# A change to a kernel

A Trainium2 kernel in Tile for eight cores. Each change is traced through the code before it is run; then its result is given, and at the end why.

## The inputs

From the reference program:

~~~python
D_MODEL = 1024
BATCH = 1
SEQ = 512
DEPTH = 2
EXPAND = 2
BRANCH = EXPAND * D_MODEL
N_HEADS = 16
QK_HALF = 64
V_DIM = 2 * QK_HALF
QK_WIDTH = N_HEADS * 2 * QK_HALF
N_MIXERS = 2
CHUNK = 128
SGU_GROUPS = 16
SGU_GROUP_DIM = BRANCH // SGU_GROUPS
N_BUCKETS = 32
MAX_DISTANCE = 128
Q_BLOCK = 128
EPS = 1e-6
N_ATTN = (DEPTH + 1) // 2
N_SGU = DEPTH // 2
kernel_name = "hybrid_diffattn_chunked_sgu"
_drawn_inputs = setup_float32
def setup_float32(seed: int = 0) -> dict:
    key = jax.random.key(0)
    ks = jax.random.split(key, 17)
    f32 = jnp.float32
    n = lambda k, shape, s: jax.random.normal(k, shape, f32) * s
    return {
        "x": n(ks[0], (BATCH, SEQ, D_MODEL), 1.0),
        "rel_bias": n(ks[1], (N_BUCKETS, N_HEADS), 0.5),
        "attn_norm": 1.0 + n(ks[2], (N_ATTN, D_MODEL), 0.02),
        "attn_w_in": n(ks[3], (N_ATTN, D_MODEL, 2 * QK_WIDTH + 2 * BRANCH), D_MODEL ** -0.5),
        "attn_lam_q1": n(ks[4], (N_ATTN, QK_HALF), 0.1),
        "attn_lam_k1": n(ks[5], (N_ATTN, QK_HALF), 0.1),
        "attn_lam_q2": n(ks[6], (N_ATTN, QK_HALF), 0.1),
        "attn_lam_k2": n(ks[7], (N_ATTN, QK_HALF), 0.1),
        "attn_subln": 1.0 + n(ks[8], (N_ATTN, V_DIM), 0.02),
        "attn_w_out": n(ks[9], (N_ATTN, BRANCH, D_MODEL), BRANCH ** -0.5),
        "sgu_norm": 1.0 + n(ks[10], (N_SGU, D_MODEL), 0.02),
        "sgu_w_in": n(ks[11], (N_SGU, D_MODEL, 3 * BRANCH), D_MODEL ** -0.5),
        "sgu_v_norm": 1.0 + n(ks[12], (N_SGU, BRANCH), 0.02),
        "sgu_w_s": n(ks[13], (N_SGU, SGU_GROUPS, CHUNK, CHUNK), CHUNK ** -0.5),
        "sgu_b_s": 1.0 + n(ks[14], (N_SGU, SGU_GROUPS, CHUNK), 0.02),
        "sgu_w_out": n(ks[15], (N_SGU, BRANCH, D_MODEL), BRANCH ** -0.5),
        "final_norm": 1.0 + n(ks[16], (D_MODEL,), 0.02),
    }
def setup_float32(seed=0):
    import zlib
    import numpy as np
    out = dict(_drawn_inputs(seed))
    spreads = {}
    factors = {'attn_lam_k1': 3.421,
     'attn_lam_q2': 3.625,
     'attn_subln': 5.257,
     'sgu_norm': 3.438,
     'sgu_v_norm': 8.0,
     'sgu_b_s': 6.214,
     'final_norm': 2.856}
    for name, (base, spread) in spreads.items():
        noise = np.random.default_rng([zlib.crc32(name.encode()), seed]).standard_normal(out[name].shape)
        drawn = base * np.exp(spread * noise) if base else spread * noise
        out[name] = __import__('jax').numpy.asarray(drawn.astype(out[name].dtype))
    for name, factor in factors.items():
        out[name] = (out[name] * factor).astype(out[name].dtype)
    return out
def setup_inputs():
    return {k: jnp.asarray(v).astype(jnp.bfloat16) for k, v in setup_float32(0).items()}
~~~

## The kernel

This version passes the check below. Lines that stand in the diff are not repeated here, as marked.

~~~python
import math
import numpy as np
import concourse.bass as bass
from concourse import mybir
AF = mybir.ActivationFunctionType
OP = mybir.AluOpType
AX = mybir.AxisListType
BF = mybir.dt.bfloat16
F32 = mybir.dt.float32
CORE = ("core_a", "core_b", "hbm")
ALL = [list(range(8))]
EPS = 1e-6
def input_shard_spec():
    return {
        "rel_bias": (None, CORE),
        "sgu_v_norm": (None, CORE),
        "sgu_w_s": (None, CORE, None, None),
        "sgu_b_s": (None, CORE, None),
    }
def _bucket(n):
    if n < 16:
        return n
    big = 16 + int(np.float32(np.log(np.float32(n) / np.float32(16))) / np.float32(math.log(8.0)) * np.float32(16))
    return min(big, 31)
def kernel(tc, ins, outs):
    nc = tc.nc
    V, S, G, T, SP = nc.vector, nc.scalar, nc.gpsimd, nc.tensor, nc.sync
    import ml_dtypes
    cst = np.zeros((128, 384), np.float32)
    cst[:, 0:128] = np.eye(128)
    cst[:, 128:256] = np.eye(128)[::-1]
    cst[:, 256:384] = np.triu(np.ones((128, 128)))
    oh = np.zeros((33, 640), np.float32)
    for j in range(640):
        n = 511 - j
        if n >= 0:
            oh[_bucket(n), j] = 1.0
        else:
            oh[32, j] = 1.0
    cst_d = nc.inline_tensor(cst.astype(ml_dtypes.bfloat16), name="cst_tab")
    oh_d = nc.inline_tensor(oh.astype(ml_dtypes.bfloat16), name="oh_tab")
    rb_d = nc.dram_tensor("rb_scratch", [2, 640], BF)
    I32 = mybir.dt.int32
    lam_init = 0.8 - 0.6 * math.exp(0.0)
    with tc.sbuf_pool(name="sb", bufs=1) as sb, tc.sbuf_pool(name="wk", bufs=3) as wk, \
# ... lines 46 to 60 stand in the diff
                s = next(sem)
                inc = cc.remote_dma_broadcast_einops(dst[:], src, remote_sem=s, rearrange="R p (S f) -> S p R f")
                cc.wait_inc(s, inc, acquire=[dst[:]])
            def ag(dst, src, pat="R p f -> S p R f"):
                s = next(sem)
                inc = cc.remote_dma_broadcast_einops(dst[:], src, remote_sem=s, repeat=pat)
                cc.wait_inc(s, inc, acquire=[dst[:]])
            def after(d, other):
                tc.add_manual_dep(d.ins, other.ins.name, mybir.DependencyInfo(
                    mybir.DependencyClass.Sync, mybir.DependencyReason.DATA), reason="keep the link free")
            xs = t("xs", [128, 4, 1024])
            C = t("C", [128, 384])
            ident, Jm, triT = C[:, 0:128], C[:, 128:256], C[:, 256:384]
            ohs = t("ohs", [33, 640])
            tab = t("tab", [33, 2])
# ... lines 76 to 296 stand in the diff
            V.tensor_reduce(ls[:], lp[:], AX.X, OP.add)
# ... lines 298 to 426 stand in the diff
            wod = ins["attn_w_out"][0].rearrange("(r h p) d -> p r h d", p=128, h=2)
            bulk = []
            def blk(out, in_, gate_on=None):
                d = SP.dma_start(out=out, in_=in_)
                if len(bulk) >= 2:
                    after(d, bulk[-2])
                if gate_on is not None:
                    after(d, gate_on)
                bulk.append(d)
            for h in range(2):
                for q in range(4):
                    blk(woh[h][:, q * 2:q * 2 + 2, :], wod[:, q * 2:q * 2 + 2, h, :])
            wsr = t("wsr", [128, 2, 128])
            SP.dma_start(out=wsr[:], in_=ins["sgu_w_s"][0].rearrange("g t s -> t g s"))
            bsr = t("bsr", [1, 256])
            SP.dma_start(out=bsr[:], in_=ins["sgu_b_s"][:, :, :].rearrange("o g t -> o (g t)"))
            si = ins["sgu_w_in"][0].rearrange("(k p) (s c) -> p k s c", p=128, c=256)
            w2 = t("w2", [128, 3, 8, 256])
            for s in (1, 2, 0):
# ... lines 446 to 452 stand in the diff
                    acc = ps("acc", [128, 256])
                    for o in range(4):
                        oc = hf * 4 + o
                        for r in range(8):
                            T.matmul(acc[:, o * 64:(o + 1) * 64], wt[h][:, r, oc * 128:(oc + 1) * 128], act[:, r, :],
                                     start=(r == 0), stop=(r == 7))
                    evac(hf, acc)
            xT = t("xT", [128, 512])
            xp = ps("xp", [128, 512], BF)
# ... lines 462 to 475 stand in the diff
            x1p = t("x1p", [128, 512], F32)
            x1 = t("x1", [128, 512], F32)
            def half(x, hf):
                return x[:, hf * 256:hf * 256 + 256]
# ... lines 480 to 534 stand in the diff
                V.scalar_tensor_tensor(m[:], th[:], 1.0, gp[:], OP.add, OP.mult)
                return m
            def u_(g, evac):
# ... lines 538 to 544 stand in the diff
                yp = ps("yps", [128, 4, 128])
                for b in range(4):
                    T.matmul(yp[:, b, :], vr[:, b, g * 128:(g + 1) * 128], wT[:, g, :], start=True, stop=True)
                yb = t(f"yb{g}", [128, 4, 128])
                V.scalar_tensor_tensor(yb[:], yp[:], gv[:, g:g + 1],
                                       bB[:, g * 128:(g + 1) * 128].unsqueeze(1).broadcast_to([128, 4, 128]),
                                       OP.mult, OP.add)
                return yb[:].rearrange("p b f -> p (b f)")
            mA = gate2(0)
            um = t("um", [128, 512])
# ... lines 555 to 567 stand in the diff
            yb1 = mix(1)
            ym = t("ym", [128, 512])
            V.tensor_tensor(ym[:], yb1, mB[:], OP.mult)
            u_(1, lambda hf, up: V.tensor_tensor(half(zT[1], hf), up[:], half(ym, hf), OP.mult))
            a2a(zA[1], zT[1][:])
            x2p = x1p
            x2 = xg
            sq2, x2g = sq, t("x2g", [128, 512])
            outproj(wph, zA[0], 0, lambda hf, acc: V.tensor_tensor(half(x2p, hf), acc[:], half(x1, hf), OP.add))
            warm(8)
            def ev3(hf, acc):
                V.tensor_tensor(half(x2, hf), acc[:], half(x2p, hf), OP.add)
                S.activation(half(sq2, hf), half(x2, hf), AF.Square)
                V.tensor_tensor(half(x2g, hf), half(x2, hf), half(Gff, hf), OP.mult)
            outproj(wph, zA[1], 1, ev3)
            sp2 = ps("sp2", [64, 1])
            fps = []
            for hf in range(2):
                fp = ps("fp", [64, 512], BF)
                fps.append(fp)
                for k in range(4):
                    kk = hf * 4 + k
                    T.transpose(fp[:, k * 128:(k + 1) * 128], x2g[:, kk * 64:(kk + 1) * 64], ident)
                for k in range(4):
# ... lines 592 to 600 stand in the diff
            ag(fin_all, fin[:])
            SP.dma_start(out=outs[0][0].rearrange("(r p) d -> p r d", p=64), in_=fin_all[:])
~~~

## The check

Each version is built for the chip and then run in the instruction-level simulator with its race detector on. The run must end, and the outputs must be finite and agree with the reference within bounds. A version can fail by a data race, a semaphore race, a deadlock, NaN or inf, wrong values, a read of memory that it has not written, or a refusal by the build. The simulator fills memory that was never written with NaN and refuses most reads of bytes that still belong to an earlier tile. Tile gives a tile its slot at its first write; tiles of one tag take their slots in the order in which the code first writes them, while other ready work may be reordered; a deadlock over slots is found when the kernel is built. The race detector takes semaphore waits and drains, with what follows from them, as order. Queue order serves between TensorE's matmuls and transposes, except in the row-tile case below; on another engine it does not order a compute instruction's write after an earlier compute instruction's read, whatever the distance. It also counts as data races, when nothing orders them, two engines on one PSUM bank and 32-partition quadrant, reads included; two matmuls from different row tiles of one tiling mode into one bank and quadrant; and two Pool instructions in which different Q7 cores both read or both write the same 16 partitions, the cores being counted from each operand's start partition. A wait on an engine's compute instruction covers its earlier compute instructions. Most reads of SBUF or PSUM bytes last written under another tensor's name are refused, padding included.

## Change 1, to the kernel above

~~~diff
--- before.py
+++ after.py
@@ -46,15 +46,16 @@
          tc.psum_pool(name="ps", bufs=8) as psp:
         def t(name, shape, dt=BF):
             return sb.tile(shape, dt, name=name)
-        def ps(name, shape, dt=F32):
-            return psp.tile(shape, dt, name=name, tag="P")
+        def ps(name, shape, dt=F32, tag="P"):
+            return psp.tile(shape, dt, name=name, tag=tag, bufs={"P": 3, "S": 3, "O": 2}[tag])
         yA = [t(f"yA{h}", [128, 8, 64]) for h in range(2)]
         hA = [t(f"hA{i}", [128, 4, 8, 64]) for i in range(2)]
         vss = t("vss", [128, 8, 4], F32)
+        R2 = t("R2", [128, 8, 64])
         zA = [t(f"zA{h}", [128, 8, 64]) for h in range(2)]
         fin_all = t("fin_all", [64, 8, 1024])
-        shared = [*yA, *hA, vss, *zA, fin_all]
-        with tc.collective(replica_groups=ALL, shared_outs=[s[:] for s in shared], sems=8) as cc, \
+        shared = [*yA, *hA, R2, vss, *zA, fin_all]
+        with tc.collective(replica_groups=ALL, shared_outs=[s[:] for s in shared], sems=9) as cc, \
                 tc.manual_schedule():
             sem = iter(cc.sems)
             def a2a(dst, src):
@@ -76,221 +77,202 @@
             grow = t("grow", [27, 128])
             lv = t("lv", [1, 4, 64])
             warmt = t("warmt", [128, 128])
-            jkt = t("jkt", [128, 512])
+            jkt = t("jkt", [128, 1024])
+            dex = t("dex", [128, 1], F32)
+            dsq = t("dsq", [128, 1], F32)
             V.memset(warmt[:], 0.0)
             V.memset(tab[32:33, :], -1e30)
-            for i in range(4):
+            SP.dma_start(out=C[:], in_=cst_d[:])
+            for i in range(3):
                 S.dma_start(out=xs[:, i, :], in_=ins["x"][0, i * 128:(i + 1) * 128, :])
-            SP.dma_start(out=C[:], in_=cst_d[:])
+            S.activation(dex[:], warmt[:, 0:1], AF.Tanh)
             SP.dma_start(out=ohs[:], in_=oh_d[:])
             SP.dma_start(out=tab[0:32, :], in_=ins["rel_bias"][:, :])
             pid = SP.partition_id()
             G.dma_start(out=grow[0:8, :], in_=ins["attn_norm"][0].rearrange("(k p) -> k p", p=128))
             for i, nm_ in enumerate(["attn_lam_q1", "attn_lam_q2", "attn_lam_k1", "attn_lam_k2"]):
                 G.dma_start(out=lv[:, i, :], in_=ins[nm_][:, :])
-            G.dma_start(out=grow[8:16, :], in_=ins["sgu_norm"][0].rearrange("(k p) -> k p", p=128))
-            G.dma_start(out=grow[16:24, :], in_=ins["final_norm"].rearrange("(k p) -> k p", p=128))
-            G.dma_start(out=grow[24:25, :], in_=ins["attn_subln"][:, :])
-            G.dma_start(out=grow[25:27, :], in_=ins["sgu_v_norm"][0].rearrange("(k p) -> k p", p=128))
             ones = t("ones", [128, 128])
             G.memset(ones[:], 1.0)
             onef = t("onef", [128, 128], F32)
             G.memset(onef[:], 1.0)
             epst = t("epst", [128, 1], F32)
             G.memset(epst[:], EPS)
-            dsq = t("dsq", [128, 1], F32)
-            S.activation(dsq[:], warmt[:, 0:1], AF.Sqrt)
             wi = ins["attn_w_in"][0].rearrange("(k p) (s c) -> p k s c", p=128, c=256)
             w = sb.tile([128, 4, 8, 256], BF, name="w", tag="w")
             def load_w(s, a, b):
                 return SP.dma_start(out=w[:, s, a:b, :], in_=wi[:, a:b, bass.ds(pid + 8 * s, 1), :])
             load_w(0, 0, 4)
             load_w(0, 4, 8)
+            SP.dma_start(out=xs[:, 3, :], in_=ins["x"][0, 384:512, :])
             load_w(1, 0, 8)
+            load_w(2, 0, 8)
+            load_w(3, 0, 8)
             def warm(n):
                 wt_ = ps("warm", [128, 128])
                 for _ in range(n):
                     T.matmul(wt_[:], warmt[:], warmt[:], start=True, stop=True)
-            warm(26)
+            warm(24)
             rsb = t("rsb", [2, 640])
             gc = t("gc", [128, 27], F32)
             Gp = t("Gp", [128, 2, 512])
             Gb = t("Gb", [128, 2, 512])
             hT = t("hT", [128, 8, 512])
             ss = t("ss", [128, 4], F32)
-            def load_block(i):
+            rs = t("rs", [128, 4], F32)
+            dR = t("dR", [128, 4, 128], F32)
+            def load_block(i, act=True):
+                if not act:
+                    S.activation(jkt[:], xs[:, i, :], AF.Square, scale=1.0 / 32, accum_out=ss[:, i:i + 1])
                 for hf in range(2):
-                    tp = ps("tp", [128, 4, 128], BF)
+                    tp = ps("tp", [128, 4, 128], BF, tag="PS"[hf])
                     for k in range(4):
                         T.transpose(tp[:, k, :], xs[:, i, (hf * 4 + k) * 128:(hf * 4 + k + 1) * 128], ident)
                     dst = hT[:, hf * 4:hf * 4 + 4, i * 128:(i + 1) * 128]
-                    if hf == 0:
+                    if hf == 0 or not act:
                         V.tensor_copy(dst, tp[:])
                     else:
                         S.activation(dst, tp[:], AF.Copy)
-            def gram(i):
-                gr = ps("gr", [128, 128])
+                if act:
+                    S.activation(jkt[:], xs[:, i, :], AF.Square, scale=1.0 / 32, accum_out=ss[:, i:i + 1])
+            def gfold(r):
                 for k in range(8):
-                    blk = hT[:, k, i * 128:(i + 1) * 128]
-                    T.matmul(gr[:], blk, blk, start=(k == 0), stop=(k == 7))
-                V.scalar_tensor_tensor(jkt[:, 0:128], gr[:], 1.0, ident, OP.mult, OP.mult, accum_out=ss[:, i:i + 1])
+                    V.tensor_scalar(hT[:, k, r:r + 256], hT[:, k, r:r + 256], gc[:, k:k + 1], None, OP.mult)
+            def rstd(i):
+                G.tensor_scalar(rs[:, i:i + 1], ss[:, i:i + 1], EPS, -0.5, OP.add, OP.pow)
+                V.tensor_scalar(dR[:, i, :], ident, rs[:, i:i + 1], None, OP.mult)
             load_block(0)
+            load_block(1)
+            gps = ps("gps", [128, 8], BF, tag="O")
+            T.transpose(gps[:], grow[0:8, :], ident[0:8, 0:8])
+            V.tensor_copy(gc[:, 0:8], gps[:])
             for a, b in ((0, 512), (512, 640)):
-                rp = ps("rp", [2, 512])
+                rp = ps("rp", [2, 512], tag="O")
                 T.matmul(rp[:, 0:b - a], tab[:, :], ohs[:, a:b], start=True, stop=True)
                 S.activation(rsb[:, a:b], rp[:, 0:b - a], AF.Copy)
-            SP.dma_start(out=rb_d[:, :], in_=rsb[:])
-            load_w(2, 0, 8)
-            SP.dma_start(out=Gp[:], in_=bass.AP(rb_d, 0, [[1, 128], [640, 2], [1, 512]]))
-            load_w(3, 0, 8)
-            load_block(1)
-            gram(0)
-            gps = ps("gps", [128, 8], BF)
-            T.transpose(gps[:], grow[0:8, :], ident[0:8, 0:8])
-            V.tensor_copy(gc[:, 0:8], gps[:])
+            G.dma_start(out=rb_d[:, :], in_=rsb[:])
+            G.dma_start(out=Gp[:], in_=bass.AP(rb_d, 0, [[1, 128], [640, 2], [1, 512]]))
+            gfold(0)
             load_block(2)
-            gram(1)
-            load_block(3)
-            gram(2)
-            gram(3)
-            for k in range(4):
-                V.tensor_scalar(hT[:, k, :], hT[:, k, :], gc[:, k:k + 1], None, OP.mult)
-            ms = t("ms", [128, 4], F32)
-            sd = t("sd", [128, 4], F32)
-            rs = t("rs", [128, 4], F32)
-            S.activation(sd[:], ss[:], AF.Sqrt, scale=1.0 / 1024, bias=epst[:])
-            for k in range(4, 6):
-                V.tensor_scalar(hT[:, k, :], hT[:, k, :], gc[:, k:k + 1], None, OP.mult)
-            V.reciprocal(rs[:], sd[:])
-            for k in range(6, 8):
-                V.tensor_scalar(hT[:, k, :], hT[:, k, :], gc[:, k:k + 1], None, OP.mult)
-            dR = t("dR", [128, 4, 128], F32)
-            V.tensor_tensor(dR[:], ident.unsqueeze(1).broadcast_to([128, 4, 128]),
-                            rs[:].unsqueeze(2).broadcast_to([128, 4, 128]), OP.mult)
-            dex = t("dex", [128, 1], F32)
-            S.activation(dex[:], sd[:, 0:1], AF.Tanh)
+            G.dma_start(out=grow[8:16, :], in_=ins["sgu_norm"][0].rearrange("(k p) -> k p", p=128))
+            G.dma_start(out=grow[16:24, :], in_=ins["final_norm"].rearrange("(k p) -> k p", p=128))
+            G.dma_start(out=grow[24:25, :], in_=ins["attn_subln"][:, :])
+            G.dma_start(out=grow[25:27, :], in_=ins["sgu_v_norm"][0].rearrange("(k p) -> k p", p=128))
             qT = [t(f"qT{h}", [128, 512]) for h in range(2)]
             kT = [t(f"kT{h}", [128, 512]) for h in range(2)]
             vs = t("vs", [128, 4, 256])
             sg = t("sg", [128, 4, 256])
             R = t("R", [128, 512], F32)
-            def proj(s, h):
+            pq = [ps("pj", [128, 512]) for h in range(2)]
+            def qproj(r, kh):
+                for h in range(2):
+                    for k in range(kh * 4, kh * 4 + 4):
+                        T.matmul(pq[h][:, r:r + 256], w[:, 0, k, h * 128:(h + 1) * 128], hT[:, k, r:r + 256],
+                                 start=(k == 0), stop=(k == 7))
+            def kproj(h):
                 pj = ps("pj", [128, 512])
                 for k in range(8):
-                    T.matmul(pj[:], w[:, s, k, h * 128:(h + 1) * 128], hT[:, k, :], start=(k == 0), stop=(k == 7))
+                    T.matmul(pj[:], w[:, 1, k, h * 128:(h + 1) * 128], hT[:, k, :], start=(k == 0), stop=(k == 7))
                 return pj
-            def proj_evac(s, h, pj):
-                if s == 0:
-                    V.scalar_tensor_tensor(qT[h][:], pj[:], 0.125, R[:], OP.mult, OP.mult)
-                else:
-                    V.tensor_tensor(kT[h][:], pj[:], R[:], OP.mult)
+            def qe(h):
+                V.scalar_tensor_tensor(qT[h][:], pq[h][:], 0.125, R[:], OP.mult, OP.mult)
+            def ke(h, pj):
+                V.tensor_tensor(kT[h][:], pj[:], R[:], OP.mult)
             def proj_v(b):
                 pj = ps("pjv", [128, 256])
                 for k in range(8):
                     T.matmul(pj[:], hT[:, k, b * 128:(b + 1) * 128], w[:, 2, k, :], start=(k == 0), stop=(k == 7))
                 S.activation(vs[:, b, :], pj[:], AF.Copy, scale=rs[:, b:b + 1])
-            def proj_g(b):
+            def gate(b):
                 pj = ps("pjg", [128, 256])
                 for k in range(8):
                     T.matmul(pj[:], hT[:, k, b * 128:(b + 1) * 128], w[:, 3, k, :], start=(k == 0), stop=(k == 7))
-                return pj
-            def gate(b, pj):
                 th = wk.tile([128, 256], F32, name="th", bufs=2)
                 S.activation(th[:], pj[:], AF.Tanh, scale=hrs[:, b:b + 1])
                 V.scalar_tensor_tensor(sg[:, b, :], th[:], 1.0, pj[:], OP.add, OP.mult)
             nm = t("nm", [128, 2, 4, 2], F32)
             ll = t("ll", [128, 2, 4, 2], F32)
             rl = t("rl", [128, 2, 4], F32)
-            cf = t("cf", [128, 2, 4], F32)
-            Ps, dgs, sSs, pts, aTs, ops = {}, {}, {}, {}, {}, {}
-            def SC(h, i):
-                n = (i + 1) * 128
-                for f in range(2):
-                    sp = ps("sp", [128, 512])
-                    lo, hi = 64 * f, 64 * f + 64
-                    T.matmul(sp[:, 0:n], qT[h][lo:hi, i * 128:(i + 1) * 128], kT[h][lo:hi, 0:n], start=True, stop=True)
-                    sS = wk.tile([128, 512], F32, name="sS", bufs=4)
-                    sSs[h, i, f] = (sS, sp)
-            def MX(h, i):
-                n = (i + 1) * 128
-                for f in range(2):
-                    sS, sp = sSs[h, i, f]
-                    V.tensor_tensor_reduce(sS[:, 0:n], sp[:, 0:n], Gb[:, h, 512 - n:512], -1.0, 3e38, OP.add, OP.min,
-                                           nm[:, h, i, f:f + 1])
-            def EX(h, i):
+            Ps, dgs, pts, aTs, ops = {}, {}, {}, {}, {}
+            def SM(h, i):
                 n = (i + 1) * 128
                 P = wk.tile([128, 2, 512], BF, name="P", bufs=4)
                 Ps[h, i] = P
+                sps_ = []
                 for f in range(2):
-                    sS, _ = sSs[h, i, f]
+                    sp = ps("sp", [128, 512], tag="S")
+                    lo, hi = 64 * f, 64 * f + 64
+                    T.matmul(sp[:, 0:n], qT[h][lo:hi, i * 128:(i + 1) * 128], kT[h][lo:hi, 0:n], start=True, stop=True)
+                    sps_.append(sp)
+                for f in range(2):
+                    sS = wk.tile([128, 512], F32, name="sS", bufs=4)
+                    V.tensor_tensor_reduce(sS[:, 0:n], sps_[f][:, 0:n], Gb[:, h, 512 - n:512], -1.0, 3e38, OP.add, OP.min,
+                                           nm[:, h, i, f:f + 1])
                     S.activation(P[:, f, 0:n], sS[:, 0:n], AF.Exp, scale=-1.0, bias=nm[:, h, i, f:f + 1],
                                  accum_out=ll[:, h, i, f:f + 1])
-            def CF(h, i):
-                V.reciprocal(rl[:, h, i:i + 1], ll[:, h, i, 1:2])
-                V.scalar_tensor_tensor(cf[:, h, i:i + 1], ll[:, h, i, 0:1], nlam[:], rl[:, h, i:i + 1], OP.mult, OP.mult)
+            def CF(h, i, eng):
+                l1, l2 = ll[:, h, i, 0:1], ll[:, h, i, 1:2]
                 dg = wk.tile([128, 128], BF, name="dg", bufs=4)
-                V.tensor_scalar(dg[:], ident, cf[:, h, i:i + 1], None, OP.mult)
+                if eng is V:
+                    V.reciprocal(rl[:, h, i:i + 1], l2)
+                else:
+                    G.tensor_scalar(rl[:, h, i:i + 1], l2, 0.0, -1.0, OP.add, OP.pow)
+                eng.tensor_scalar(dg[:], idn[:], rl[:, h, i:i + 1], l1, OP.mult, OP.mult)
+                G.tensor_scalar(B1[:, h, i:i + 1], l1, l1, ems[:, i:i + 1], OP.mult, OP.mult)
                 dgs[h, i] = dg
-            def PT(h, i):
+            def PT(h, i, eng):
+                n = (i + 1) * 128
                 P, dg = Ps[h, i], dgs[h, i]
                 pt = ps("pt", [128, 512])
                 for j in range(i + 1):
                     T.matmul(pt[:, j * 128:(j + 1) * 128], P[:, 0, j * 128:(j + 1) * 128], ident, start=True, stop=False)
                     T.matmul(pt[:, j * 128:(j + 1) * 128], P[:, 1, j * 128:(j + 1) * 128], dg[:], start=False, stop=True)
-                pts[h, i] = pt
-            def EV(h, i, act):
-                n = (i + 1) * 128
                 aT = wk.tile([128, 512], BF, name="aT", bufs=4)
-                if act:
-                    S.activation(aT[:, 0:n], pts[h, i][:, 0:n], AF.Copy)
+                if eng is S:
+                    S.activation(aT[:, 0:n], pt[:, 0:n], AF.Copy)
                 else:
-                    V.tensor_copy(aT[:, 0:n], pts[h, i][:, 0:n])
+                    V.tensor_copy(aT[:, 0:n], pt[:, 0:n])
                 aTs[h, i] = aT
             def AV(h, i):
-                o = ps("o", [128, 128])
+                o = ps("o", [128, 128], tag="O")
                 ops[h, i] = o
                 for j in range(i + 1):
                     T.matmul(o[:], aTs[h, i][:, j * 128:(j + 1) * 128], vs[:, j, h * 128:(h + 1) * 128],
                              start=(j == 0), stop=(j == i))
+                S.activation(jkt[:, 0:128], o[:], AF.Square, scale=sms[:, i:i + 1], accum_out=oss[:, h, i:i + 1])
+                G.tensor_scalar(orr[:, h, i:i + 1], oss[:, h, i:i + 1], B1[:, h, i:i + 1], -0.5, OP.add, OP.pow)
             oss = t("oss", [128, 2, 4], F32)
             orr = t("orr", [128, 2, 4], F32)
             B1 = t("B1", [128, 2, 4], F32)
             yT = [t(f"yT{h}", [128, 512]) for h in range(2)]
-            def SQ(h, i):
-                S.activation(jkt[:, 128:256], ops[h, i][:], AF.Square, accum_out=oss[:, h, i:i + 1])
-            def bias1(h):
-                l1 = ll[:, h, :, 0]
-                V.tensor_tensor(B1[:, h, :], l1, l1, OP.mult)
-                V.tensor_tensor(B1[:, h, :], B1[:, h, :], ems[:], OP.mult)
-            def newton(out, x, n, tag):
-                y = wk.tile([128, n], F32, name="nwy", tag=tag + "y", bufs=1)
-                a = wk.tile([128, n], F32, name="nwa", tag=tag + "a", bufs=1)
-                V.tensor_scalar(y[:].bitcast(I32), x.bitcast(I32), -0.5, float(0x5f3759df), OP.mult, OP.add)
-                for it in range(3):
-                    V.scalar_tensor_tensor(a[:], y[:], -0.5, y[:], OP.mult, OP.mult)
-                    V.tensor_tensor(a[:], a[:], x, OP.mult)
-                    V.scalar_tensor_tensor(out if it == 2 else y[:], a[:], 1.5, y[:], OP.add, OP.mult)
             ys = {}
             def Y(h, i):
                 y = wk.tile([128, 128], BF, name="y", bufs=4)
                 V.scalar_tensor_tensor(y[:], ops[h, i][:], orr[:, h, i:i + 1],
                                        sg[:, i, h * 128:(h + 1) * 128], OP.mult, OP.mult)
                 ys[h, i] = y
-            def YT(h, order, act_rows):
-                yp = {}
-                for i in order:
-                    yp[i] = ps("yp", [128, 128], BF)
-                    T.transpose(yp[i][:], ys[h, i][:], ident)
-                for i in order:
-                    if i in act_rows:
-                        S.activation(yT[h][:, i * 128:(i + 1) * 128], yp[i][:], AF.Copy, scale=gsub[:])
-                    else:
-                        V.tensor_scalar(yT[h][:, i * 128:(i + 1) * 128], yp[i][:], gsub[:], None, OP.mult)
-                a2a(yA[h], yT[h][:])
-            pq0 = proj(0, 0)
-            Rp = ps("Rp", [128, 512])
-            T.matmul(Rp[:], onef[:], dR[:].rearrange("p a b -> p (a b)"), start=True, stop=True)
-            S.activation(R[:], Rp[:], AF.Copy)
+            def YT(h, i, eng):
+                yp = ps("yp", [128, 128], BF)
+                T.transpose(yp[:], ys[h, i][:], ident)
+                if eng is S:
+                    S.activation(yT[h][:, i * 128:(i + 1) * 128], yp[:], AF.Copy, scale=gsub[:])
+                else:
+                    V.tensor_scalar(yT[h][:, i * 128:(i + 1) * 128], yp[:], gsub[:], None, OP.mult)
+            qproj(0, 0)
+            load_block(3, False)
+            qproj(0, 1)
+            gfold(256)
+            for i in range(4):
+                rstd(i)
+            Rp = ps("Rp", [128, 512], tag="O")
+            Rq = ps("Rq", [128, 128], tag="O")
+            for i in range(3):
+                T.matmul(Rp[:, i * 128:(i + 1) * 128], onef[:], dR[:, i, :], start=True, stop=True)
+            S.activation(R[:, 0:384], Rp[:, 0:384], AF.Copy)
+            qproj(256, 0)
+            qproj(256, 1)
+            T.matmul(Rq[:], onef[:], dR[:, 3, :], start=True, stop=True)
+            S.activation(R[:, 384:512], Rq[:], AF.Copy)
             lp = t("lp", [1, 2, 64], F32)
             V.tensor_tensor(lp[:], lv[:, 0:2, :], lv[:, 2:4, :], OP.mult)
             ls = t("ls", [1, 2], F32)
@@ -298,129 +280,97 @@
             le = t("le", [1, 2], F32)
             S.activation(le[:], ls[:], AF.Exp)
             nl1 = t("nl1", [1, 1], F32)
-            V.tensor_tensor(nl1[:], le[:, 1:2], le[:, 0:1], OP.subtract)
-            V.tensor_scalar(nl1[:], nl1[:], -lam_init, None, OP.add)
+            G.tensor_tensor(nl1[:], le[:, 1:2], le[:, 0:1], OP.subtract)
+            G.tensor_scalar(nl1[:], nl1[:], -lam_init, None, OP.add)
             hrs = t("hrs", [128, 4], F32)
-            V.tensor_scalar(hrs[:], rs[:], 0.5, None, OP.mult)
-            V.tensor_scalar(ms[:], ss[:], 1.0 / (1024 * 128), EPS / 128, OP.mult, OP.add)
+            G.tensor_scalar(hrs[:], rs[:], 0.5, None, OP.mult)
+            ms = t("ms", [128, 4], F32)
+            G.tensor_scalar(ms[:], ss[:], EPS, 1.0 / 128, OP.add, OP.mult)
             ems = t("ems", [128, 4], F32)
-            V.tensor_scalar(ems[:], ms[:], 128 * EPS, None, OP.mult)
-            proj_evac(0, 0, pq0)
-            pk0 = proj(1, 0)
-            proj_evac(1, 0, pk0)
-            nlp = ps("nlp", [128, 1])
+            G.tensor_scalar(ems[:], ms[:], 128 * EPS, None, OP.mult)
+            sms = t("sms", [128, 4], F32)
+            G.tensor_scalar(sms[:], ms[:], 0.0, 0.5, OP.add, OP.pow)
+            qe(0)
+            pk0 = kproj(0)
+            qe(1)
+            ke(0, pk0)
+            gf = ps("gf", [128, 512], tag="S")
+            T.matmul(gf[:], Jm, Gp[:, 0, :], start=True, stop=True)
+            S.activation(Gb[:, 0, :], gf[:], AF.Copy)
+            proj_v(0)
+            SM(0, 3)
+            nlp = ps("nlp", [128, 1], tag="O")
             T.matmul(nlp[:], onef[0:1, :], nl1[:], start=True, stop=True)
             nlam = t("nlam", [128, 1], F32)
-            for h in range(2):
-                gf = ps("gf", [128, 512])
-                T.matmul(gf[:], Jm, Gp[:, h, :], start=True, stop=True)
-                if h == 0:
-                    S.activation(Gb[:, h, :], gf[:], AF.Copy)
-                else:
-                    V.tensor_copy(Gb[:, h, :], gf[:])
             V.tensor_copy(nlam[:], nlp[:])
-            proj_v(0)
-            SC(0, 3)
-            MX(0, 3)
-            proj_v(1)
-            EX(0, 3)
-            proj_v(2)
-            SC(0, 2)
-            MX(0, 2)
-            CF(0, 3)
-            proj_v(3)
-            EX(0, 2)
-            SC(0, 1)
-            SC(0, 0)
-            pq1 = proj(0, 1)
-            MX(0, 1)
-            MX(0, 0)
-            CF(0, 2)
-            EX(0, 1)
-            EX(0, 0)
-            PT(0, 3)
-            EV(0, 3, False)
-            proj_evac(0, 1, pq1)
-            CF(0, 1)
-            CF(0, 0)
-            pk1 = proj(1, 1)
-            PT(0, 2)
-            EV(0, 2, True)
-            proj_evac(1, 1, pk1)
-            AV(0, 3)
-            SQ(0, 3)
-            gp2 = ps("gps2", [128, 27], BF)
+            idn = t("idn", [128, 128], F32)
+            V.tensor_scalar(idn[:], ident, nlam[:], None, OP.mult)
+            pk1 = kproj(1)
+            SM(0, 2)
+            ke(1, pk1)
+            CF(0, 3, G)
+            gp2 = ps("gps2", [128, 27], BF, tag="O")
             T.transpose(gp2[:], grow[:], ident[0:27, 0:27])
             V.tensor_copy(gc[:, 8:27], gp2[:, 8:27])
             gsub = t("gsub", [128, 1], F32)
-            V.tensor_scalar(gsub[:], gc[:, 24:25], 0.5 * (1.0 - lam_init), None, OP.mult)
-            SC(1, 3)
-            MX(1, 3)
-            PT(0, 1)
-            PT(0, 0)
+            G.tensor_scalar(gsub[:], gc[:, 24:25], 0.5 * (1.0 - lam_init), None, OP.mult)
+            proj_v(1)
+            SM(0, 1)
+            CF(0, 2, G)
+            gf = ps("gf", [128, 512], tag="P")
+            T.matmul(gf[:], Jm, Gp[:, 1, :], start=True, stop=True)
+            S.activation(Gb[:, 1, :], gf[:], AF.Copy)
+            proj_v(2)
+            SM(0, 0)
+            CF(0, 1, G)
+            proj_v(3)
+            SM(1, 3)
+            CF(0, 0, G)
+            PT(0, 3, S)
+            gate(3)
+            SM(1, 2)
+            CF(1, 3, G)
+            PT(0, 2, S)
+            AV(0, 3)
+            gate(2)
+            SM(1, 1)
+            CF(1, 2, G)
+            PT(0, 1, S)
             AV(0, 2)
-            SQ(0, 2)
-            EX(1, 3)
-            EV(0, 1, True)
-            EV(0, 0, True)
-            pg = proj_g(0)
-            gate(0, pg)
+            Y(0, 3)
+            gate(1)
+            SM(1, 0)
+            CF(1, 1, V)
+            PT(0, 0, S)
             AV(0, 1)
+            Y(0, 2)
+            gate(0)
+            CF(1, 0, V)
+            PT(1, 3, S)
             AV(0, 0)
-            SC(1, 2)
-            MX(1, 2)
-            CF(1, 3)
-            SQ(0, 1)
-            SQ(0, 0)
-            EX(1, 2)
-            pg = proj_g(1)
-            gate(1, pg)
-            SC(1, 1)
-            MX(1, 1)
-            CF(1, 2)
-            EX(1, 1)
-            bias1(0)
-            tm = t("tm", [128, 4], F32)
-            V.tensor_tensor(tm[:], oss[:, 0, :], ms[:], OP.mult)
-            V.tensor_tensor(tm[:], tm[:], B1[:, 0, :], OP.add)
-            pg = proj_g(2)
-            SC(1, 0)
-            MX(1, 0)
-            EX(1, 0)
-            gate(2, pg)
-            newton(orr[:, 0, :], tm[:], 4, "n4")
-            PT(1, 3)
-            EV(1, 3, True)
-            CF(1, 1)
-            CF(1, 0)
-            for i in range(3):
-                Y(0, i)
-            pg = proj_g(3)
-            gate(3, pg)
-            Y(0, 3)
-            bias1(1)
-            PT(1, 2)
-            EV(1, 2, False)
-            S.activation(dsq[:], ll[:, 1, 0, 0:1], AF.Sqrt)
-            PT(1, 1)
-            EV(1, 1, True)
-            PT(1, 0)
-            EV(1, 0, False)
+            Y(0, 1)
+            YT(0, 3, V)
+            PT(1, 2, V)
             AV(1, 3)
-            SQ(1, 3)
-            YT(0, range(4), (1, 3))
+            Y(0, 0)
+            YT(0, 2, S)
+            YT(0, 1, V)
+            PT(1, 1, V)
             AV(1, 2)
-            SQ(1, 2)
+            Y(1, 3)
+            YT(0, 0, S)
+            a2a(yA[0], yT[0][:])
+            PT(1, 0, V)
             AV(1, 1)
-            SQ(1, 1)
+            Y(1, 2)
+            YT(1, 3, S)
             AV(1, 0)
-            SQ(1, 0)
-            so = t("so", [128, 4], F32)
-            for i in (3, 2, 1, 0):
-                S.activation(so[:, i:i + 1], oss[:, 1, i:i + 1], AF.Sqrt, scale=ms[:, i:i + 1], bias=B1[:, 1, i:i + 1])
-                V.reciprocal(orr[:, 1, i:i + 1], so[:, i:i + 1])
-                Y(1, i)
-            YT(1, (3, 2, 1, 0), (3, 1))
+            Y(1, 1)
+            YT(1, 2, V)
+            Y(1, 0)
+            YT(1, 1, S)
+            YT(1, 0, V)
+            a2a(yA[1], yT[1][:])
             xm = t("xm", [64, 1024])
             SP.dma_start(out=xm[:], in_=ins["x"][0].rearrange("(r p) d -> p r d", p=64)[:, bass.ds(pid, 1), :])
             woh = [t(f"wo{h}", [128, 8, 1024]) for h in range(2)]
@@ -446,7 +396,7 @@
                 blk(w2[:, s, :, :], si[:, :, bass.ds(pid + 8 * s, 1), :])
             wph = [t("wp0", [128, 8, 1024]), sb.tile([128, 8, 1024], BF, name="wp1", tag="w")]
             wpd = ins["sgu_w_out"][0].rearrange("(r h p) d -> p r h d", p=128, h=2)
-            for q in range(4):
+            for q in range(2):
                 blk(wph[0][:, q * 2:q * 2 + 2, :], wpd[:, q * 2:q * 2 + 2, 0, :])
             def outproj(wt, act, h, evac):
                 for hf in range(2):
@@ -462,14 +412,6 @@
             for k in range(8):
                 T.transpose(xp[:, k * 64:(k + 1) * 64], xm[:, k * 128:(k + 1) * 128], ident[0:64, 0:64])
             S.activation(xT[:], xp[:], AF.Copy)
-            wT = t("wT", [128, 2, 128])
-            wtp = ps("wtp", [128, 2, 128], BF)
-            for g in range(2):
-                T.transpose(wtp[:, g, :], wsr[:, g, :], ident)
-            bp = ps("bp", [128, 256])
-            T.matmul(bp[:], ones[0:1, :], bsr[:], start=True, stop=True)
-            bB = t("bB", [128, 256])
-            S.activation(bB[:], bp[:], AF.Copy, scale=0.5)
             Gs = t("Gs", [128, 8, 64])
             Gf = t("Gf", [128, 8, 64])
             gv = t("gv", [128, 2], F32)
@@ -480,55 +422,80 @@
             def ev0(hf, acc):
                 V.tensor_tensor(half(x1p, hf), acc[:], half(xT, hf), OP.add)
             outproj(woh, yA[0], 0, ev0)
-            V.tensor_tensor(wT[:], wtp[:], triT.unsqueeze(1).broadcast_to([128, 2, 128]), OP.mult)
             V.tensor_scalar(gv[:], gc[:, 25:27], 0.5, None, OP.mult)
             V.tensor_copy(Gs[:], gc[:, 8:16].unsqueeze(2).broadcast_to([128, 8, 64]))
             V.tensor_copy(Gf[:], gc[:, 16:24].unsqueeze(2).broadcast_to([128, 8, 64]))
             Gsf, Gff = Gs[:].rearrange("p k f -> p (k f)"), Gf[:].rearrange("p k f -> p (k f)")
             sq = t("sq", [128, 512])
             xg = t("xg", [128, 512], F32)
+            S.activation(dsq[:], onef[:, 0:1], AF.Sqrt)
+            h2 = t("h2", [128, 8, 64])
+            h2f = h2[:].rearrange("p k f -> p (k f)")
             def ev1(hf, acc):
                 V.tensor_tensor(half(x1, hf), acc[:], half(x1p, hf), OP.add)
                 S.activation(half(sq, hf), half(x1, hf), AF.Square)
-            warm(20)
+                V.tensor_tensor(half(h2f, hf), half(x1, hf), half(Gsf, hf), OP.mult)
+                ag(hA[hf], h2[:, hf * 4:hf * 4 + 4, :], "R p k f -> S p k R f")
             outproj(woh, yA[1], 1, ev1)
-            sps = ps("sps", [128, 64])
+            sps = ps("sps", [128, 64], tag="O")
             for k in range(8):
                 T.matmul(sps[:], ones[:], sq[:, k * 64:(k + 1) * 64], start=(k == 0), stop=(k == 7))
-            for hf in range(2):
-                V.tensor_tensor(half(xg, hf), half(x1, hf), half(Gsf, hf), OP.mult)
             r1f = t("r1f", [128, 64], F32)
             S.activation(r1f[:], sps[:], AF.Sqrt, scale=1.0 / 1024, bias=epst[:])
-            r1g = t("r1g", [128, 64], F32)
-            V.reciprocal(r1g[:], r1f[:])
-            h2 = t("h2", [128, 8, 64])
-            for i in range(2):
-                V.tensor_tensor(h2[:, i * 4:i * 4 + 4, :], half(xg, i).rearrange("p (k f) -> p k f", f=64),
-                                r1g[:].unsqueeze(1).broadcast_to([128, 4, 64]), OP.mult)
-                ag(hA[i], h2[:, i * 4:i * 4 + 4, :], "R p k f -> S p k R f")
+            r1g = t("r1g", [128, 64])
+            with nc.allow_low_precision("row scale of a bf16 operand"):
+                V.reciprocal(r1g[:], r1f[:])
+            ag(R2, r1g[:])
             S.activation(dex[:], r1f[:, 0:1], AF.Tanh)
+            R2f = R2[:].rearrange("p r f -> p (r f)")
             def hsl(k, r0, r1):
                 return hA[k // 4][:, k % 4, r0:r1, :].rearrange("p r f -> p (r f)")
-            warm(36)
+            wT = t("wT", [128, 2, 128])
+            wtp = ps("wtp", [128, 2, 128], BF)
+            for g in range(2):
+                T.transpose(wtp[:, g, :], wsr[:, g, :], ident)
+            V.tensor_tensor(wT[:], wtp[:], triT.unsqueeze(1).broadcast_to([128, 2, 128]), OP.mult)
+            bp = ps("bp", [128, 256])
+            T.matmul(bp[:], ones[0:1, :], bsr[:], start=True, stop=True)
+            bB = t("bB", [128, 256])
+            S.activation(bB[:], bp[:], AF.Copy, scale=0.5)
+            warm(20)
             vr = t("vr", [128, 4, 256])
             vsum = t("vsum", [128, 4], F32)
-            vps = [ps("vp", [128, 256]) for b in range(4)]
+            vps = [ps("vp", [128, 256], tag="PPPS"[b]) for b in range(4)]
+            arrived = None
             for k0 in (0, 4):
                 for b in range(4):
                     for k in range(k0, k0 + 4):
-                        T.matmul(vps[b][:], hsl(k, 2 * b, 2 * b + 2), w2[:, 1, k, :], start=(k == 0), stop=(k == 7))
-            last_v = None
+                        mm = T.matmul(vps[b][:], hsl(k, 2 * b, 2 * b + 2), w2[:, 1, k, :], start=(k == 0), stop=(k == 7))
+                        if k0 == 4 and arrived is None:
+                            arrived = mm
+            hN = hT
+            for i in range(2):
+                V.tensor_tensor(hN[:, 4 * i:4 * i + 2, :], hA[i][:, 0:2, :, :].rearrange("p k r f -> p k (r f)"),
+                                R2f.unsqueeze(1).broadcast_to([128, 2, 512]), OP.mult)
+                V.tensor_tensor(hN[:, 4 * i + 2:4 * i + 4, :], hA[i][:, 2:4, :, :].rearrange("p k r f -> p k (r f)"),
+                                R2f.unsqueeze(1).broadcast_to([128, 2, 512]), OP.mult)
             for b in range(4):
-                last_v = V.tensor_copy(vr[:, b, :], vps[b][:])
+                V.tensor_copy(vr[:, b, :], vps[b][:])
                 S.activation(jkt[:, 0:256], vps[b][:], AF.Square, accum_out=vsum[:, b:b + 1])
             ag(vss, vsum[:])
-            for q in range(4):
-                blk(wph[1][:, q * 2:q * 2 + 2, :], wpd[:, q * 2:q * 2 + 2, 1, :], last_v if q == 0 else None)
+            for q in range(2, 6):
+                blk(wph[q // 4][:, q % 4 * 2:q % 4 * 2 + 2, :], wpd[:, q % 4 * 2:q % 4 * 2 + 2, q // 4, :], arrived if q == 2 else None)
+            for q in range(6, 8):
+                blk(wph[q // 4][:, q % 4 * 2:q % 4 * 2 + 2, :], wpd[:, q % 4 * 2:q % 4 * 2 + 2, q // 4, :])
+            rsn = ps("rsn", [128, 4], tag="O")
+            for b in range(4):
+                T.matmul(rsn[:, b:b + 1], R2f[0:1, b * 128:(b + 1) * 128], ones[0:1, 0:1], start=True, stop=True)
+            e2 = t("e2", [128, 4], F32)
+            S.activation(e2[:], rsn[:], AF.Copy)
+            G.tensor_scalar(e2[:], e2[:], 0.0, -2.0, OP.add, OP.pow)
+            G.tensor_scalar(e2[:], e2[:], EPS, None, OP.mult)
             zT = [t(f"zT{g}", [128, 512]) for g in range(2)]
             def gate2(g):
                 gp = ps("gp", [128, 512])
                 for k in range(8):
-                    T.matmul(gp[:], w2[:, 2, k, g * 128:(g + 1) * 128], hsl(k, 0, 8), start=(k == 0), stop=(k == 7))
+                    T.matmul(gp[:], w2[:, 2, k, g * 128:(g + 1) * 128], hN[:, k, :], start=(k == 0), stop=(k == 7))
                 th = wk.tile([128, 512], F32, name="th2", tag="sS", bufs=4)
                 S.activation(th[:], gp[:], AF.Tanh, scale=0.5)
                 m = wk.tile([128, 512], BF, name="mm", bufs=2)
@@ -538,7 +505,7 @@
                 for hf in range(2):
                     up = ps("up", [128, 256])
                     for k in range(8):
-                        T.matmul(up[:], w2[:, 0, k, g * 128:(g + 1) * 128], hsl(k, 4 * hf, 4 * hf + 4),
+                        T.matmul(up[:], w2[:, 0, k, g * 128:(g + 1) * 128], hN[:, k, hf * 256:hf * 256 + 256],
                                  start=(k == 0), stop=(k == 7))
                     evac(hf, up)
             def mix(g):
@@ -555,13 +522,12 @@
             u_(0, lambda hf, up: V.tensor_tensor(half(um, hf), up[:], half(mA, hf), OP.mult))
             vst = t("vst", [128, 4], F32)
             V.tensor_reduce(vst[:], vss[:].rearrange("p r b -> p b r"), AX.X, OP.add)
-            V.tensor_scalar(vst[:], vst[:], 1.0 / 2048, EPS, OP.mult, OP.add)
             vrs = t("vrs", [128, 4], F32)
-            newton(vrs[:], vst[:], 4, "n4")
+            V.scalar_tensor_tensor(vst[:], vst[:], 1.0 / 2048, e2[:], OP.mult, OP.add)
+            G.tensor_scalar(vrs[:], vst[:], 0.0, -0.5, OP.add, OP.pow)
             for b in range(4):
                 V.tensor_scalar(vr[:, b, :], vr[:, b, :], vrs[:, b:b + 1], None, OP.mult)
             mB = gate2(1)
-            S.activation(dsq[:], r1f[:, 0:1], AF.Sqrt)
             yb0 = mix(0)
             V.tensor_tensor(zT[0][:], yb0, um[:], OP.mult)
             a2a(zA[0], zT[0][:])
@@ -592,9 +558,9 @@
                     kk = hf * 4 + k
                     T.matmul(sp2[:], sq2[:, kk * 64:(kk + 1) * 64], ones[:, 0:1], start=(kk == 0), stop=(kk == 7))
             m3 = t("m3", [64, 1], F32)
-            S.activation(m3[:], sp2[:], AF.Sqrt, scale=1.0 / 1024, bias=epst[0:64, :])
+            S.activation(m3[:], sp2[:], AF.Copy, scale=1.0 / 1024)
             r3 = t("r3", [64, 1], F32)
-            V.reciprocal(r3[:], m3[:])
+            G.tensor_scalar(r3[:], m3[:], EPS, -0.5, OP.add, OP.pow)
             fin = xm
             S.activation(fin[:, 512:1024], fps[1][:], AF.Copy, scale=r3[:])
             V.tensor_scalar(fin[:, 0:512], fps[0][:], r3[:], None, OP.mult)
~~~

### Trace

1. The diff, hunk by hunk.
- Pools: `ps` takes tags P, S, O with 3, 3, 2 banks. `R2` [128,8,64] joins `shared`, and `sems` goes from 8 to 9.
- Front end: loads are reordered, `jkt` becomes 1024 wide, and `Square` with `accum_out` replaces `gram`. `gfold`, `rstd` and a split `qproj` appear, `rb_d` moves to `G`, and the `grow[8:27]` loads come later.
- Attention: `SM` merges score, max and exp. `CF` uses `idn`; `AV` makes `orr` by pow on `G`; `YT` works per block.
- Bulk loads: `range(4)` becomes `range(2)`.
- SGU: raw `h2` is gathered in `ev1`, `r1g` is gathered into `R2`, `hN = hT`, `e2` is new, and `newton` goes.
- Tail: `m3` becomes a Copy, then pow on `G`.

2. Banks and semaphores. 3+3+2 = 8 banks, which is all of PSUM. Collectives: yA 2, hA 2, R2 1, vss 1, zA 2, fin 1, in all 9, against `sems=9`. `R2` is written by `ag(R2, r1g[:])` with pattern "R p f -> S p R f", so [128,64] from 8 ranks fills [128,8,64]. The count agrees.

3. Tag P in the front end. First writes run warm, tp0, tp1, tp2, pq0, pq1, tp3, pk0. Does `load_block(3, False)` starve while both `pq` are open? Two banks hold `pq` and the third held tp2, which `V.tensor_copy` empties, so tp3 fits. pk0 reuses tp3's bank or one that `qe` releases. `qe` needs `R`, and both of its matmuls stand before `kproj(0)` on TensorE. No cycle.

4. Does the split accumulation lose sums? In `qproj(0,0)` k=0..3 go into columns 0:256 of `pq[0]`, then `pq[1]`, and `qproj(0,1)` adds k=4..7. Only then does `qproj(256,0)` issue `start` at k=0 in the same bank. The Trainium skill's PSUM page says `first_mm` clears bits over the bank and leaves data; columns 0:256 receive no later add. `Rp`'s three column groups and `rsn`'s four likewise finish before the next start.

5. Folding of `hT`. `gfold(0)` covers columns 0:256 after blocks 0 and 1. `gfold(256)` covers 256:512 after blocks 2 and 3, and before `qproj(256,0)`. `gc[:, 0:8]` comes from `grow[0:8, :]`, loaded earlier. `grow[8:27]` is loaded before the whole-tile transpose `gp2`. Every byte has a writer before its read.

6. Norm arithmetic. Scale 1/32 squared is 1/1024, so `ss` is already the mean and `rs=(ss+EPS)^-0.5`. `ms=(ss+EPS)/128` equals the old expression. `sms` is its root, so `oss` holds o²·ms. `B1` is l1²·`ems`. Their sum to -0.5 is what Newton produced. `dg = ident*nlam*(1/l2)*l1` equals the old `cf` diagonal. Values hold.

7. Tag O in attention, two banks. AV(0,3) and AV(0,2) fill both; Y(0,3) stands before AV(0,1), and Y(0,2) before AV(0,0). Middle: AV(1,3) meets only (0,0), since Y(0,1) stands above it. Last: AV(1,0) comes after Y(1,2), with (1,1) live. Y(0,3) reads `sg` of block 3, and `gate(3)` is earlier. The lifetimes fit.

8. Tag S, three banks, two per `SM`. Each `sp` is read by `tensor_tensor_reduce` in the same call, so the next call waits only on VectorE. The two row tiles, partitions 0:64 and 64:128, write separate tiles and hence separate banks; a reused bank passes through a VectorE read first.

9. Work tile `P` with bufs=4. (0,3), (0,2), (0,1), (0,0) fill it, and SM(1,3) writes a fifth before `PT(0, 3, S)` reads the first. Is this a slot deadlock? The blocked instruction is ScalarE's exp of (1,3). TensorE still goes on: the `sp` matmuls of SM(1,3) need S banks that VectorE frees. PT(0,3) then needs P(0,3), `dg` from `CF(0,3,G)` and a P bank; `pjv` was emptied by ScalarE ahead of the blocked exp. PT(0,3) finishes, the slot frees, and the exp runs. Only PT(0,3)'s own evacuation queues behind the exp. The next trip, SM(1,2), waits on PT(0,2). Its P bank needs proj_v(3)'s evacuation, ahead of exp(1,2) on ScalarE. The loop does not close.

10. Other rotating tiles. A fifth `dg` comes in CF(1,3), after PT(0,3). A fifth `y` comes in Y(1,3), after YT(0,3), and Y(1,0) after YT(0,0). `aT` is consumed one or two blocks later. None exceeds its four.

11. Pool operands. All new `G` arithmetic reads SBUF, `ss`, `ll`, `oss`, `m3` and `e2` among it. `m3` and `e2` are copied out of PSUM by ScalarE first. Operands start at partition 0, so cores keep their own partitions. Tile's dependencies order the in-place chain on `e2`. The `rb_d` store and its reload are both on `G`; the reload ends at element 127+640+511 = 1278, below 1280. Queue order would not suffice there, but the tensor dependency that Tile tracks gives a wait.

12. SGU. `h2` is x1·Gs unscaled, so v lacks the row factor R. `rsn` puts R of each token on partitions, `e2=EPS/R²`, and `vrs=(mean v²+EPS/R²)^-0.5` restores the same normalised v. Gate and u read `hN`, which is `hA` times `R2f` with matching [128,2,512] shapes. A bf16 R costs a rounding of a few parts in a thousand, and `nc.allow_low_precision` wraps that reciprocal.

13. SGU banks and loads. `vps` takes "PPPS", three P banks and one S, after `wtp` and `bp` are read. `gate2` waits for the `vr` and Square reads, which do not depend on it. In the tail sp2, fp0 and fp1 are three P. `wph` q=0,1 precede; q=2..7 follow, with q=2 gated on `arrived`, a matmul that needs no bulk load from that group. `wp1` replaces `w` in slot "w", and `w`'s last readers are the gates. All eight pieces of weight are loaded.

14. Forecast: no fault is established. The riskiest new access is the fifth `P` tile in SM(1,3), closed by `PT(0, 3, S)` being TensorE work that does not wait on the blocked exp. Pow on Pool is the remaining dependence, and the Trainium skill does not say that Pool lacks it. A pass is expected.

Verdict before the run: it passes the check (chance of passing: 73 in 100).

### Result

The version was refused by the build.

~~~text
AssertionError: tensor_scalar on nc.gpsimd: op0=add and op1=pow must each be one of bypass, add, subtract, mult, max, min, is_equal, is_gt, is_ge, is_le, is_lt, the Pool engine's TENSOR_SCALAR op set (neuron-cc: NCC_IXCG966 "Instruction engine check failed (Pool)"; a bit-vector op pair is a Vector-engine-only form there, NCC_IBIR766). not_equal and the bit-vector ops run on nc.vector.tensor_scalar; divide, pow, mod and abs_max on neither engine's tensor_scalar
~~~

## Trying a fix

The message refuses `tensor_scalar` on `nc.gpsimd` with op0=add and op1=pow: `pow` is in neither engine's set, so moving the call to VectorE cures nothing. The pair first stands in `rstd`: `G.tensor_scalar(rs[:, i:i + 1], ss[:, i:i + 1], EPS, -0.5, OP.add, OP.pow)`. The change wrote this in place of the Sqrt activation and `newton`. Six further lines hold the same slip: `rl` with -1.0, `orr` with -0.5, `sms` with 0.5, `e2` with -2.0, `vrs` and `r3` with -0.5. A repair has to supply these powers from permitted operations. The removed `newton` does so without a Sqrt table and passed before; it serves `rs`, `orr`, `vrs` and `r3`. Reciprocals serve `rl` and `e2`. Since `ms` is (ss+EPS)/128, `ms*rs*sqrt(128)` is its root.

~~~diff
--- before.py
+++ after.py
@@ -139,7 +139,17 @@
                 for k in range(8):
                     V.tensor_scalar(hT[:, k, r:r + 256], hT[:, k, r:r + 256], gc[:, k:k + 1], None, OP.mult)
-            def rstd(i):
-                G.tensor_scalar(rs[:, i:i + 1], ss[:, i:i + 1], EPS, -0.5, OP.add, OP.pow)
-                V.tensor_scalar(dR[:, i, :], ident, rs[:, i:i + 1], None, OP.mult)
+            def newton(out, x, n, p=128):
+                y = wk.tile([p, n], F32, name="nwy", tag=f"nwy{p}_{n}", bufs=1)
+                a = wk.tile([p, n], F32, name="nwa", tag=f"nwa{p}_{n}", bufs=1)
+                V.tensor_scalar(y[:].bitcast(I32), x.bitcast(I32), -0.5, float(0x5f3759df), OP.mult, OP.add)
+                for it in range(3):
+                    V.scalar_tensor_tensor(a[:], y[:], -0.5, y[:], OP.mult, OP.mult)
+                    V.tensor_tensor(a[:], a[:], x, OP.mult)
+                    V.scalar_tensor_tensor(out if it == 2 else y[:], a[:], 1.5, y[:], OP.add, OP.mult)
+            def rstd():
+                V.tensor_scalar(rs[:], ss[:], EPS, None, OP.add)
+                newton(rs[:], rs[:], 4)
+                for i in range(4):
+                    V.tensor_scalar(dR[:, i, :], ident, rs[:, i:i + 1], None, OP.mult)
             load_block(0)
             load_block(1)
@@ -214,8 +224,5 @@
                 l1, l2 = ll[:, h, i, 0:1], ll[:, h, i, 1:2]
                 dg = wk.tile([128, 128], BF, name="dg", bufs=4)
-                if eng is V:
-                    V.reciprocal(rl[:, h, i:i + 1], l2)
-                else:
-                    G.tensor_scalar(rl[:, h, i:i + 1], l2, 0.0, -1.0, OP.add, OP.pow)
+                V.reciprocal(rl[:, h, i:i + 1], l2)
                 eng.tensor_scalar(dg[:], idn[:], rl[:, h, i:i + 1], l1, OP.mult, OP.mult)
                 G.tensor_scalar(B1[:, h, i:i + 1], l1, l1, ems[:, i:i + 1], OP.mult, OP.mult)
@@ -241,5 +248,7 @@
                              start=(j == 0), stop=(j == i))
                 S.activation(jkt[:, 0:128], o[:], AF.Square, scale=sms[:, i:i + 1], accum_out=oss[:, h, i:i + 1])
-                G.tensor_scalar(orr[:, h, i:i + 1], oss[:, h, i:i + 1], B1[:, h, i:i + 1], -0.5, OP.add, OP.pow)
+                tv = wk.tile([128, 1], F32, name="tv", bufs=2)
+                V.tensor_tensor(tv[:], oss[:, h, i:i + 1], B1[:, h, i:i + 1], OP.add)
+                newton(orr[:, h, i:i + 1], tv[:], 1)
             oss = t("oss", [128, 2, 4], F32)
             orr = t("orr", [128, 2, 4], F32)
@@ -263,6 +272,5 @@
             qproj(0, 1)
             gfold(256)
-            for i in range(4):
-                rstd(i)
+            rstd()
             Rp = ps("Rp", [128, 512], tag="O")
             Rq = ps("Rq", [128, 128], tag="O")
@@ -290,5 +298,6 @@
             G.tensor_scalar(ems[:], ms[:], 128 * EPS, None, OP.mult)
             sms = t("sms", [128, 4], F32)
-            G.tensor_scalar(sms[:], ms[:], 0.0, 0.5, OP.add, OP.pow)
+            G.tensor_tensor(sms[:], ms[:], rs[:], OP.mult)
+            G.tensor_scalar(sms[:], sms[:], math.sqrt(128.0), None, OP.mult)
             qe(0)
             pk0 = kproj(0)
@@ -490,6 +499,6 @@
             e2 = t("e2", [128, 4], F32)
             S.activation(e2[:], rsn[:], AF.Copy)
-            G.tensor_scalar(e2[:], e2[:], 0.0, -2.0, OP.add, OP.pow)
-            G.tensor_scalar(e2[:], e2[:], EPS, None, OP.mult)
+            V.reciprocal(e2[:], e2[:])
+            V.scalar_tensor_tensor(e2[:], e2[:], EPS, e2[:], OP.mult, OP.mult)
             zT = [t(f"zT{g}", [128, 512]) for g in range(2)]
             def gate2(g):
@@ -525,5 +534,5 @@
             vrs = t("vrs", [128, 4], F32)
             V.scalar_tensor_tensor(vst[:], vst[:], 1.0 / 2048, e2[:], OP.mult, OP.add)
-            G.tensor_scalar(vrs[:], vst[:], 0.0, -0.5, OP.add, OP.pow)
+            newton(vrs[:], vst[:], 4)
             for b in range(4):
                 V.tensor_scalar(vr[:, b, :], vr[:, b, :], vrs[:, b:b + 1], None, OP.mult)
@@ -561,5 +570,6 @@
             S.activation(m3[:], sp2[:], AF.Copy, scale=1.0 / 1024)
             r3 = t("r3", [64, 1], F32)
-            G.tensor_scalar(r3[:], m3[:], EPS, -0.5, OP.add, OP.pow)
+            V.tensor_scalar(m3[:], m3[:], EPS, None, OP.add)
+            newton(r3[:], m3[:], 1, 64)
             fin = xm
             S.activation(fin[:, 512:1024], fps[1][:], AF.Copy, scale=r3[:])
~~~

No `pow` remains in the printed code, and each replacement gives the same value. VectorE now waits for ScalarE's square in `AV`, but each exp that waits for a `P` slot needs only a `PT` whose inputs and banks come before that wait, so no cycle should close. The small Newton tiles take a few bytes. The refusal came at the first such call, so a later build refusal, race or slot fault may still be hidden; that keeps the chance moderate. Chance of passing: 62 in 100.

The patched version passed the check.

The run confirms that the build refused only the `pow` calls, and the patch cures the fault; the patched version was not run on a chip. Given up: Pool's part in six of seven powers, and the per-block `rs`, since `rstd()` waits for all of `ss`. No hunk was tested alone. "In place of the Sqrt activation and `newton`" is false of `rs`, which came from `AF.Sqrt` and `V.reciprocal`. "The same value" holds up to rounding.

## Why change 1 failed

The rule is printed in the build's message: an operation has to be in the set of its instruction form on its engine, wherever the operands lie. All operands here are in SBUF, and they are not the objection. Before the change the replaced lines kept clear of the rule, since their roots and reciprocals came from `AF.Sqrt`, `V.reciprocal` and the bit trick of `newton`.

On a chip. The build refuses this version, so no program exists and nothing reaches a chip.

The trace in hindsight. Step 11 went wrong. Under "Pool operands" it tested memory ("reads SBUF") and start partition, and never asked whether Pool's `tensor_scalar` has the operation in `OP.add, OP.pow`. Step 14 saw the gap, "Pow on Pool is the remaining dependence", and let it pass for want of a stated prohibition; that was taken as permission. The printed diff gave the warning: no removed line uses `OP.pow`, while seven added calls depend on it. The exact list of operations is printed in the message.

Two smaller slips do not bear on the refusal. Step 3 says "both of its matmuls" of `R`, but there are four: three into `Rp` and one into `Rq`. Step 6 says that Newton produced the old roots; in attention that holds for head 0 only, since head 1 used `AF.Sqrt` with `V.reciprocal`. The patched version keeps the order of the `SM` and `PT` calls, and it built and passed, which agrees with step 9's conclusion.

To carry over. When a change moves arithmetic to the Pool engine with an operation that the replaced lines did not use, check that operation against the instruction form and the engine, not only the operands' memory; the lack of a stated prohibition does not make it legal.
